# A change to a kernel

A Trainium2 kernel in raw Bass. Each change is traced through the code before it is run; then its result is given, and at the end why.

## The inputs

From the reference program:

~~~python
D_MODEL = 2048
BATCH = 1
SEQ = 256
DEPTH = 1
CHUNK = 64
D_MIX = D_MODEL
D_LRU = D_MIX // 2
D_POOL = D_MIX - D_LRU
LRU_HEADS = 16
LRU_HEAD_DIM = D_LRU // LRU_HEADS
CONV_WIDTH = 4
LRU_C = 8.0
POOL_WINDOWS = (2, 4, 8, 16)
POOL_GROUPS = len(POOL_WINDOWS)
POOL_GROUP_DIM = D_POOL // POOL_GROUPS
D_FF = ((8 * D_MODEL + 3 * 256 - 1) // (3 * 256)) * 256
N_MOD = 6
EPS = 1e-6
RET_HEADS = 4
RET_HEAD_DIM = 256
RET_WIDTH = RET_HEADS * RET_HEAD_DIM
RET_CHUNK = 128
RET_ROPE_THETA = 10000.0
MOBA_HEADS = 8
MOBA_HEAD_DIM = 128
MOBA_WIDTH = MOBA_HEADS * MOBA_HEAD_DIM
MOBA_BLOCK = 256
MOBA_TOPK = 3
MOBA_Q_CHUNK = 64
ROPE_THETA = 500000.0
ROT_DIM = MOBA_HEAD_DIM // 4
D_FF_2 = 5632
CONV_WIDTH_2 = 3
IN_SIZES = (RET_WIDTH, RET_WIDTH, RET_WIDTH, RET_WIDTH,
            MOBA_WIDTH, MOBA_WIDTH, MOBA_WIDTH,
            D_MODEL, D_MODEL)
IN_TOTAL = sum(IN_SIZES)
_drawn_inputs = setup_inputs
def setup_inputs(seed=0):
    out = dict(first_inputs(seed))
    for name, value in second_inputs(seed + 1).items():
        if name != "x":
            out[name + "_2"] = value
    return out
def setup_inputs(seed=0):
    import zlib
    import numpy as np
    out = dict(_drawn_inputs(seed))
    spreads = {}
    factors = {'g_norm_mix': 3.073,
     'b_conv': 3.804,
     'b_rg_a': 8.0,
     'b_rg_i': 8.0,
     'g_norm_ffn': 3.075,
     'ret_norm_w_2': 3.356,
     'conv_b_2': 8.0}
    for name, (base, spread) in spreads.items():
        noise = np.random.default_rng([zlib.crc32(name.encode()), seed]).standard_normal(out[name].shape)
        drawn = base * np.exp(spread * noise) if base else spread * noise
        out[name] = __import__('jax').numpy.asarray(drawn.astype(out[name].dtype))
    for name, factor in factors.items():
        out[name] = (out[name] * factor).astype(out[name].dtype)
    return out
~~~

## The kernel

This version passes the check below. Parts that the changes do not touch are left out, as marked.

~~~python
from contextlib import ExitStack
import concourse.bass as bass
import concourse.mybir as mybir
import numpy as np
F32 = mybir.dt.float32
F32R = mybir.dt.float32r
ACT = mybir.ActivationFunctionType
ALU = mybir.AluOpType
AX = mybir.AxisListType
P = 128
T = 256
D = 2048
DB = D // P
SLAB = 256
CHUNKS = 4
KT = DB // CHUNKS
RAW = 8
RING = 4
EPS = 1e-6
D_LRU = D // 2
LRU_HEAD = 64
LB = D_LRU // P
# ... lines 23 to 27 left out
N_MOD = 6
# ... lines 29 to 34 left out
IN_SLABS = (2 * D_LRU + D_LRU) // SLAB
OUT_SLABS = D // SLAB
# ... lines 37 to 71 stand in the diff
PARAMS = {}
_at = 0
for _name, _rows in (
    ("c", DB), ("b_ada", N_MOD * DB), ("g_norm_mix", DB), ("w_conv", CONV * LB), ("b_conv", LB), ("b_rg_a", LB),
# ... lines 76 to 79 left out
    PARAMS[_name] = (_at, _rows)
    _at += _rows
N_PARAMS = _at
class Steps:
    def __init__(self):
        self.base, self.done = 0, 0
# ... lines 86 to 90 left out
        self.base, self.done = self.outer + i * per, 0
    def leave(self, turns):
        assert self.done == self.per, (self.done, self.per)
        self.base, self.done = self.outer + turns * self.per, 0
def build(nc, dram, out):
    ctx = ExitStack()
    def at(name, shape, offset, dt=F32):
        return nc.alloc_sbuf_tensor_at(name, shape, dt, offset=offset)
    top = 16512
    def place(size):
        nonlocal top
        where, top = top, top + size
        return where
    raw = at("raw", [P, RAW, KT, SLAB], place(RAW * KT * SLAB * 4))
    split = at("split", [P, RING, KT, 2, SLAB], place(RING * KT * 2 * SLAB * 4), F32R)
    H_AT = place(DB * 2 * T * 4)
    h_s = at("h_s", [P, DB, 2, T], H_AT, F32R)
    MID = place(DB * 2 * T * 4)
# ... lines 109 to 112 left out
    val4 = at("val4", [P, 4, T], val_at)
    par = at("par", [P, N_PARAMS], place(N_PARAMS * 4))
    mod = at("mod", [P, N_MOD * DB], place(N_MOD * DB * 4))
# ... lines 116 to 122 stand in the diff
    lam_p = at("lam_p", [P, LB], place(32))
    lam_8 = at("lam_8", [P, LB], place(32))
    lam_n8 = at("lam_n8", [P, LB], place(32))
# ... lines 126 to 130 left out
    SSQ = place(2048)
    ssq = at("ssq", [P, 2, T], SSQ)
    RSTD = place(1024)
    rstd = at("rstd", [P, T], RSTD)
    F = place(0)
    mid_s = at("mid_s", [P, DB, 2, T], MID, F32R)
# ... lines 137 to 140 left out
    gate_i = at("gate_i", [P, LB, T], MID + 24576)
    qk_r = at("qk_r", [P, RET_HEADS, 2, 2, T], MID)
    o_r = at("o_r", [P, LB, 2, T], MID, F32R)
# ... lines 144 to 152 stand in the diff
    lru_t = at("lru_t", [P, LB, T], F + 28672)
    xc = at("xc", [P, LB, T], F + 36960)
# ... lines 155 to 171 left out
    ssq_gf = at("ssq_gf", [P, 2, T], F + 20480)
    rstd_h = at("rstd_h", [P, T], F + 47360)
# ... lines 174 to 177 left out
    assert F + 49504 <= nc.sbuf_usable_end, (F + 49504, nc.sbuf_usable_end)
    def col(name, k=0, n=1):
        a = PARAMS[name][0] + k
# ... lines 181 to 186 stand in the diff
    hi_ready = sem("hi_ready")
    lo_ready = sem("lo_ready")
# ... lines 189 to 192 left out
    x_loaded = sem("x_loaded")
    side_loaded = sem("side_loaded")
# ... lines 195 to 208 stand in the diff
    ssq_added = sem("ssq_added")
    gf_squared = sem("gf_squared")
# ... lines 211 to 213 left out
    ssq_summed = sem("ssq_summed")
    var_ready = sem("var_ready")
    std_ready = sem("std_ready")
    norm_t = sem("norm_t")
    norm_hi = sem("norm_hi")
    h_ready = sem("h_ready")
# ... lines 220 to 224 left out
    gates_read = sem("gates_read")
# ... lines 226 to 267 left out
    S_IN = 0
    S_OUT = S_IN + IN_SLABS
    S_FFN = S_OUT + OUT_SLABS
# ... lines 271 to 277 left out
        S, pairs = first, 0
# ... lines 279 to 283 left out
        for first in (S_FFN, S_FFN2):
# ... lines 285 to 290 left out
    def _(sp):
        sp.dma_start(par[:, :], dram["params"]).then_inc(params_loaded, 16)
        def load(pair, c, src, kt=KT):
            if not (isinstance(pair, int) and pair == 0):
                sp.wait_ge(lo_ready, 2 * CHUNKS * pair + c - RAW + 1)
            sp.dma_start(raw[:, c, 0:kt, :].rearrange("p k n -> p (k n)"), src).then_inc(raw_loaded[c], 16)
# ... lines 297 to 320 stand in the diff
            elif S < S_FFN:
                src = dram["w_out"][S - S_OUT, c]
            else:
                src = (dram["w_ffn_gate"], dram["w_ffn_up"])[S % 2][(S - S_FFN) // 2, c]
# ... lines 325 to 346 left out
        for j in range(4):
            sp.wait_ge(out_ready, j + 1)
            sp.dma_start(out.rearrange("(b p) t -> p b t", p=P)[:, 4 * j:4 * j + 4, :], out_t[:, 4 * j:4 * j + 4, :])\
              .then_inc(stored, 16)
        sp.wait_ge(stored, 64)
# ... lines 352 to 357 stand in the diff
        pool.memset(pool_x[:, :, 0:WPAD], 0.0).then_inc(constants, 1)
        pool.memset(pool_a[:, :, 0:WPAD], 0.0).then_inc(constants, 1)
        for n in range(16):
# ... lines 361 to 367 stand in the diff
                    .then_inc(side_loaded, 16)
        pool.wait_ge(chunk_used, CHUNKS * S_FFN)
        pool.dma_start(rope_r[:, :, :], dram["rope_r"]).then_inc(tables_loaded, 16)
        pool.dma_start(rope_m[:, :, :], dram["rope_m"]).then_inc(tables_loaded, 16)
        pool.dma_start(decay[:, :, :], dram["decay"]).then_inc(tables_loaded, 16)
        pool.dma_start(cmask[:, :], dram["cmask"]).then_inc(tables_loaded, 16)
        pool.dma_start(perm[:, :], dram["perm"]).then_inc(tables_loaded, 16)
    @block.tensor
    def _(pe):
        def slab(S, s, acts, kt=KT, guard=None, tok=False, rides=False, after=None):
            if not (isinstance(S, int) and S < 2):
                pe.wait_ge(evacuated, evac_count_of(S) - 1)
            for c in range(CHUNKS):
                if guard is not None:
# ... lines 382 to 388 stand in the diff
            pe.wait_ge(lo_ready, G + 1)
            for k in range(kt):
                start, stop = first and k == 0, last and k == kt - 1
                for b in range(2):
                    if tok:
                        pe.matmul(ps[:, s, b, :], acts[:, k0 + k, 0, b * P:(b + 1) * P],
                                  split[:, slot, k, :, :].rearrange("p h n -> p (h n)"), start=start, stop=False)
                        mm = pe.matmul(ps[:, s, b, 0:SLAB], acts[:, k0 + k, 1, b * P:(b + 1) * P],
                                       split[:, slot, k, 0, :], start=False, stop=stop)
                    else:
                        pe.matmul(ps[:, s, b, :], split[:, slot, k, 0, b * P:(b + 1) * P],
                                  acts[:, k0 + k, :, :].rearrange("p h t -> p (h t)"), start=start, stop=False)
                        mm = pe.matmul(ps[:, s, b, 0:T], split[:, slot, k, 1, b * P:(b + 1) * P],
                                       acts[:, k0 + k, 0, :], start=False, stop=stop)
            mm.then_inc(chunk_used, 1)
# ... lines 404 to 463 stand in the diff
                pe.wait_ge(side_loaded, 16 * 5)
            if q >= 1:
                pe.wait_ge(gates_read, q)
            for b in range(2):
                blk = 2 * q + b
                pe.matmul(pm[b][:, 0:T], rg_a[:, blk, :], xc[:, blk, :], start=True, stop=True)
                mm = pe.matmul(pm[b][:, T:2 * T], rg_i[:, blk, :], xc[:, blk, :], start=True, stop=True)
# ... lines 471 to 481 stand in the diff
            slab(S_IN + q, q % 2, h_s, guard=normed(0) if q == 0 else None, rides=True)
# ... lines 483 to 491 left out
        def ffn(first, k_h, n_sq, h_s, mid_s, n_in=None):
# ... lines 493 to 609 left out
        ffn(S_FFN2, 3, 4, mid_s, h_s, n_in=3)
    @block.scalar
    def _(act):
        def convert(pair, s, c, kt=KT):
            G = 2 * CHUNKS * pair + CHUNKS * s + c
            act.wait_ge(raw_loaded[CHUNKS * s + c], 16 * (pair + 1))
            if not (isinstance(pair, int) and G < RING):
                act.wait_ge(chunk_used, G - RING + 1)
            act.activation(split[:, c, 0:kt, 0, :], raw[:, CHUNKS * s + c, 0:kt, :], ACT.Copy).then_inc(hi_ready, 1)
        def copy_low(E, s, used):
# ... lines 620 to 622 left out
            act.activation(low[:, s, :, :], ps[:, s, :, T:2 * T], ACT.Copy).then_inc(low_copied, 1)
        offset = [0]
        def turn(pair, s, mid=None, kt_next=KT):
# ... lines 626 to 632 left out
            S = 2 * pair + s
            copy_low(S + offset[0], s, CHUNKS * S + CHUNKS)
# ... lines 635 to 649 stand in the diff
                k_h, dst, gains = pre
                for b in range(2 * j, 2 * j + 2):
                    act.activation(dst[:, b, 0, :], x_t[:, b, :], ACT.Copy, scale=gains[:, b:b + 1]).then_inc(norm_hi, 1)
                if k_h == 2:
                    for b in range(2):
                        sq = act.activation(sq_gf[:, j % 2, b, :], x_t[:, 2 * j + b, :], ACT.Square,
                                            scale=col("g_norm_final", 2 * j + b))
                    sq.then_inc(gf_squared, 1)
            act.activation(val[:, j % 2, :, :], x_t[:, 2 * j:2 * j + 2, :], ACT.Square).then_inc(squared, 1)
        def root(n):
            act.wait_ge(var_ready, n + 1)
# ... lines 661 to 677 stand in the diff
                act.wait_ge(ssq_added, j - 1)
            act.activation(val[:, j % 2, :, :], x_t[:, 2 * j:2 * j + 2, :], ACT.Square).then_inc(squared, 1)
# ... lines 680 to 687 stand in the diff
                blk = 2 * q + b
                act.activation(gate_r[:, blk, :], pm[b][:, 0:T], ACT.Sigmoid, bias=col("b_rg_a", blk))
                last = act.activation(gate_i[:, blk, :], pm[b][:, T:2 * T], ACT.Sigmoid, bias=col("b_rg_i", blk))
            last.then_inc(gates_read, 1)
        def lru_decay(half):
            if half == 0:
                act.wait_ge(lam_ready, 1)
                act.wait_ge(gates_read, 4)
                act.wait_ge(conv_ready, 4)
            for blk in range(4 * half, 4 * half + 4):
                act.activation(lru_t[:, blk, :], gate_r[:, blk, :], ACT.Tanh, scale=lam_n8[:, blk:blk + 1])
            for blk in range(4 * half, 4 * half + 4):
                last = act.activation(gate_r[:, blk, :], gate_r[:, blk, :], ACT.Exp, scale=lam_8[:, blk:blk + 1])
# ... lines 701 to 707 stand in the diff
                    lru_decay(q - 5)
# ... lines 709 to 723 left out
        def y_high(j):
            act.wait_ge(y_full, j + 1)
            act.activation(mid_s[:, LB + 2 * j:LB + 2 * j + 2, 0, :], xc[:, 2 * j:2 * j + 2, :], ACT.Copy).then_inc(y_hi, 1)
        def pool_high(g):
            act.wait_ge(pool_mm, g + 1)
# ... lines 729 to 735 stand in the diff
            turn(q // 2, q % 2, mid=first_mid(q))
        gelu(3)
        y_high(3)
        for q in range(OUT_SLABS):
# ... lines 740 to 746 stand in the diff
        def ffn(first, n_sq, pre=None):
            for g, gu, n, down, kt, pairs in groups(first):
                def hidden_pair(i, kt_next=KT, mid=None):
                    pair = i + gu // 2
                    def up_mid(c):
                        if c == 0 and first == S_FFN:
                            act.wait_ge(evacuated, pair * 2 + 1)
                            act.activation(val[:, 0, :, :], val[:, 0, :, :], ACT.Silu).then_inc(act_done, 1)
                        elif c == 0:
                            act.wait_ge(val_ready, i + (pairs + 1))
                            act.activation(conv_o[:, 0, :, :], conv_o[:, 0, :, :], ACT.Silu).then_inc(act_done, 1)
                        if mid is not None:
                            mid(2 * i + 1, c)
                    turn(pair, 0, mid=mid and (lambda c: mid(2 * i, c)))
                    turn(pair, 1, mid=up_mid, kt_next=kt_next)
                done = 0
# ... lines 763 to 769 stand in the diff
                with act.Fori(done, n - 1) as i:
                    hidden_pair(i)
                hidden_pair(n - 1, kt)
# ... lines 773 to 863 left out
    def _(dve):
        steps = Steps()
        def own(ins):
            ins.then_inc(dve_step, 1)
            dve.wait_ge(dve_step, steps.next())
        def convert(pair, s, c, kt=KT):
            G = 2 * CHUNKS * pair + CHUNKS * s + c
            dve.wait_ge(hi_ready, G + 1)
            dve.tensor_tensor(split[:, c, 0:kt, 1, :], raw[:, CHUNKS * s + c, 0:kt, :],
                              split[:, c, 0:kt, 0, :].bitcast(F32), ALU.subtract).then_inc(lo_ready, 1)
        def evacuate(E, s, dst, scale=None):
# ... lines 875 to 885 left out
            ins.then_inc(evacuated, 1)
            dve.wait_ge(evacuated, E + 1)
        offset = [0]
        def turn(pair, s, dst, mid=None, kt_next=KT, scale=None):
            for c in range(CHUNKS):
                if s == 0:
                    convert(pair, 1, c, kt_next)
                else:
                    convert(pair + 1, 0, c, kt_next)
# ... lines 895 to 936 stand in the diff
                dve.tensor_copy(ssq[:, :, :], val[:, 0, :, :]).then_inc(ssq_added, 1)
            else:
                dve.wait_ge(ssq_added, OUT_SLABS * n + j)
# ... lines 940 to 948 stand in the diff
        def inverse(n):
            dve.wait_ge(std_ready, n + 1)
            own(dve.reciprocal(rstd[:, :], rstd[:, :]))
# ... lines 952 to 976 stand in the diff
                if gate is None:
                    ins = dve.tensor_tensor(xs, xs, dst_val[:, b, :], ALU.add)
                else:
                    ins = dve.scalar_tensor_tensor(out=xs, in0=dst_val[:, b, :],
                                                   scalar=mod[:, gate * DB + 2 * k + b:gate * DB + 2 * k + b + 1],
                                                   in1=xs, op0=ALU.mult, op1=ALU.add)
            return ins
        dve.wait_ge(params_loaded, 16)
        dve.wait_ge(c_ready, 1)
# ... lines 986 to 998 stand in the diff
        dve.wait_ge(lam_exp, 1)
        own(dve.tensor_scalar(lam_z[:, :], lam_e[:, :], 2.0, None, ALU.add))
# ... lines 1001 to 1007 left out
        own(dve.scalar_tensor_tensor(out=lam_p[:, :], in0=lam_p[:, :], scalar=1.0, in1=lam_z[:, :],
                                     op0=ALU.add, op1=ALU.mult))
        own(dve.tensor_scalar(lam_e[:, :], lam, 0.0, None, ALU.min))
        own(dve.scalar_tensor_tensor(out=lam_z[:, :], in0=lam_p[:, :], scalar=-2.0, in1=lam_e[:, :],
# ... lines 1012 to 1030 stand in the diff
                for b in range(2):
                    blk = 2 * q + b
                    src = xr_pad[:, blk, tap:tap + T]
                    w = col("w_conv", tap * LB + blk)
                    if j == 0:
                        ins = dve.tensor_scalar(xc[:, blk, :], src, w, col("b_conv", blk), ALU.mult, ALU.add)
                    else:
                        ins = dve.scalar_tensor_tensor(out=xc[:, blk, :], in0=src, scalar=w, in1=xc[:, blk, :],
# ... lines 1039 to 1041 left out
            ins.then_inc(conv_ready, 1)
# ... lines 1043 to 1065 left out
        def y_low(j):
            dve.wait_ge(y_hi, j + 1)
            dve.tensor_tensor(mid_s[:, LB + 2 * j:LB + 2 * j + 2, 1, :], xc[:, 2 * j:2 * j + 2, :],
                              mid_s[:, LB + 2 * j:LB + 2 * j + 2, 0, :].bitcast(F32), ALU.subtract).then_inc(y_ready, 1)
        def windows(g):
# ... lines 1071 to 1078 left out
            for b in range(2):
                ins = dve.tensor_tensor(val[:, g % 2, b, 0:w - 1], head[:, b, :], inv_n[:, 0:w - 1], ALU.mult)
# ... lines 1081 to 1086 left out
            dve.wait_ge(pooled, g + 1)
# ... lines 1088 to 1100 stand in the diff
                    input_gate(q - 6)
                if c == 1 and q in (8, 9):
# ... lines 1103 to 1105 left out
                if c == 1 and q >= 9:
                    gated(q - 9)
# ... lines 1108 to 1114 stand in the diff
                dst = xr_pad[:, 2 * q:2 * q + 2, PAD:]
            elif q < 8:
# ... lines 1117 to 1125 left out
        def pre_low(pre, j):
            k_h, dst, gains = pre
            for b in range(2 * j, 2 * j + 2):
                dve.wait_ge(norm_hi, DB * k_h + b + 1)
                dve.scalar_tensor_tensor(out=dst[:, b, 1, :], in0=x_t[:, b, :], scalar=gains[:, b:b + 1],
                                         in1=dst[:, b, 0, :].bitcast(F32), op0=ALU.mult, op1=ALU.subtract).then_inc(h_ready, 1)
# ... lines 1132 to 1141 left out
        def residual_turn(S, k, gate, n_norm, pair, s, kt_next=KT, mid=None, last=False, pre=None):
# ... lines 1143 to 1172 left out
                    gained(k)
        def out_mid(q):
# ... lines 1175 to 1189 stand in the diff
                tap = CONV_2 - 1 - j
                for b in range(2):
                    src = up_pad[:, s, b, tap:tap + T]
# ... lines 1193 to 1195 left out
                    if j == 0:
                        bias = par[:, bass.ds(k + PARAMS["conv_b_2"][0], 1)]
# ... lines 1198 to 1203 left out
        def ffn(first, n_sq, gate, mid_s=mid_s, pre=None):
            scale = rstd if first == S_FFN2 else None
            for g, gu, n, down, kt, pairs in groups(first):
                h0 = (first == S_FFN2) * (FB // 2) + pairs
                def hidden_pair(i, kt_next=KT, mid=None):
                    pair = i + gu // 2
                    h = i + h0
                    if first == S_FFN:
                        turn(pair, 0, val[:, 0, :, :], mid=mid and (lambda c: mid(2 * i, c)))
                        turn(pair, 1, val[:, 1, :, :], mid=mid and (lambda c: mid(2 * i + 1, c)), kt_next=kt_next)
                        a, b = val[:, 0, :, :], val[:, 1, :, :]
                    else:
                        turn(pair, 0, up_pad[:, 0, :, PAD_2:], mid=mid, scale=scale)
                        conv_2(0, i + pairs).then_inc(val_ready, 1)
                        turn(pair, 1, up_pad[:, 1, :, PAD_2:], kt_next=kt_next, scale=scale)
                        own(conv_2(1, i + pairs))
                        a, b = conv_o[:, 0, :, :], conv_o[:, 1, :, :]
                    dve.wait_ge(act_done, h + 1 + act_before)
                    hid = (lambda part: mid_s[:, 2 * i:2 * i + 2, part, :]) if isinstance(i, int) else \
                        (lambda part: mid_s[:, bass.ds(i * 2, 2), part, :])
                    dve.tensor_tensor(hid(0), a, b, ALU.mult)
                    own(dve.tensor_tensor(b, a, b, ALU.mult))
                    dve.tensor_tensor(hid(1), b, hid(0).bitcast(F32), ALU.subtract).then_inc(mid_ready, 1)
                act_before = 0 if first == S_FFN else 4 + 16
                done = 0
                if first == S_FFN and g == 0:
# ... lines 1230 to 1236 stand in the diff
                        if c == 2:
                            variance(3)
                        if c == 3:
                            inverse(3)
                    done = 1
# ... lines 1242 to 1248 left out
                if g == 0 and gate is not None:
                    dve.wait_ge(mod_ready, ADA_PARTS)
# ... lines 1251 to 1269 left out
        ffn(S_FFN, 2, 5, pre=(2, h_s, gain))
# ... lines 1271 to 1415 left out
        ffn(S_FFN2, 4, None, mid_s=h_s)
# ... lines 1417 to 1450 left out
    rows = [a[name].reshape(-1, P) for name in PARAMS]
# ... lines 1452 to 1470 left out
        at = 0
# ... lines 1472 to 1480 left out
    dram = {k[3:]: nc.dram_tensor(k, v.shape, F32, kind="ExternalInput").ap() for k, v in arrays.items()}
# ... lines 1482 to 1485 left out
~~~

## The check

Each version is built for the chip and then run in the instruction-level simulator with its race detector on. The run must end, and the outputs must be finite and agree with the reference within bounds. A version can fail by a data race, a semaphore race, a deadlock, NaN or inf, wrong values, a read of memory that it has not written, or a refusal by the build. The simulator fills memory that was never written with NaN and refuses most reads of bytes that still belong to an earlier tile.

## Change 1, to the kernel above

~~~diff
--- before.py
+++ after.py
@@ -37,35 +37,24 @@
 IN2_SLABS = (4 * 1024 + 3 * 1024 + 2 * D) // SLAB
 ADA_COLS = 1024
 ADA_PARTS = N_MOD * D // ADA_COLS
-ADA_FIRST = 4
-ADA_RING = 8
-RIDE_RING = 5
+ADA_FIRST = ADA_PARTS - 1
+RIDE_PARTS = range(ADA_FIRST, ADA_PARTS)
+ADA_ORDER = (2, 0, 3, 1, 4, 5, 8, 6, 9, 7, 10, 11)
+PIECES = DB // 2
+EARLY = 4
+EARLY_RING = 5
+LATE_RING = 3
 def _rides():
-    at = {S: ([0, 1, 2, 3], []) for S in range(5)}
-    at.update({5: ([0, 1, 2, 3], [3]), 6: ([0, 1, 2, 3], [1, 2, 3])})
-    for S in range(7, 19):
-        at[S] = ([0, 1, 2, 3], [3] if (S - 7) % 3 < 2 else [2, 3])
-    for S in range(20, 30):
-        at[S] = ([0, 1, 2] if S % 5 < 4 else [0, 1, 2, 3], [])
-    return [(S, c, engine) for S, chunks in sorted(at.items()) for c in range(CHUNKS)
-            for engine, mine in zip(("vector", "tensor"), chunks) if c in mine]
+    at = []
+    for n in range(EARLY, ADA_PARTS):
+        if n < 10:
+            at += [12 * (n - EARLY) + d for d in (0, 1, 2, 4, 5, 6, 8, 9)]
+        else:
+            at += [CHUNKS * 20 + 20 * (n - 10) + 2 * d for d in range(PIECES)]
+    return at
 RIDE_AT = _rides()
-RIDE_SLABS = RIDE_AT[-1][0] + 1
-RIDE_PARTS = range(ADA_FIRST, ADA_PARTS)
-assert len(RIDE_AT) == len(RIDE_PARTS) * DB
-def _pieces(part, engine=None):
-    first = (part - ADA_FIRST) * DB
-    return [p for p in range(first, first + DB) if engine in (None, RIDE_AT[p][2])]
-TURN_AT = {part: max(RIDE_AT[_pieces(part)[-1]][0] + 1, 5) for part in RIDE_PARTS}
-def _counts():
-    done = {"vector": ADA_FIRST * DB, "tensor": 0}
-    piece_count, part_count = {}, {}
-    for piece, (_, _, engine) in enumerate(RIDE_AT):
-        done[engine] += 1
-        piece_count[piece] = done[engine]
-        part_count[ADA_FIRST + piece // DB] = done["vector"]
-    return piece_count, part_count
-PIECE_COUNT, PART_COUNT = _counts()
+LAST_RIDE = {n: RIDE_AT[PIECES * (n - EARLY) + PIECES - 1] for n in range(EARLY, ADA_PARTS)}
+RIDE_SLABS = (LAST_RIDE[ADA_PARTS - 1] + 3) // CHUNKS + 1
 IN_ORDER = [*range(0, 4), *range(8, 12), *range(4, 8)]
 IN2_ORDER = [*range(16, 28), *range(0, 16), *range(28, 44)]
 V_SLABS = [*range(8, 12), *range(20, 24)]
@@ -116,7 +105,7 @@
     ident = at("ident", [P, P], place(P * 4))
     ones = at("ones", [P, P], place(P * 4))
     gain = at("gain", [P, DB], place(DB * 4))
-    c_act = at("c_act", [P, DB], place(DB * 4))
+    sel = at("sel", [P, 2], place(32))
     lam_e = at("lam_e", [P, LB], place(32))
     lam_z = at("lam_z", [P, LB], place(32))
     lam_q = at("lam_q", [P, LB], place(32))
@@ -144,9 +133,10 @@
     v_r = at("v_r", [P, 2, 1024], MID + 16384)
     g_r = at("g_r", [P, LB, T], MID + 24576)
     sig_m = at("sig_m", [P, DB, T], MID + 16384)
-    acc = at("acc", [P, 2, ADA_COLS], F)
-    ride = at("ride", [P, RIDE_RING, ADA_COLS], F + 8192)
-    ada = at("ada", [P, ADA_RING, ADA_COLS], H_AT)
+    ride = at("ride", [P, LATE_RING, 2, ADA_COLS], F)
+    ride_2 = at("ride_2", [P, EARLY_RING - LATE_RING, 2, ADA_COLS], MID + 16384)
+    row = at("row", [P, 512], F + 24576)
+    c_pad = at("c_pad", [P, DB, 32], F + 26624)
     w_pool = at("w_pool_sb", [P, 4, 2, 256], MID + 8192)
     PAD = CONV - 1
     xr_pad = at("xr_pad", [P, LB, PAD + T], F + 28672)
@@ -181,6 +171,8 @@
         return par[:, a:a + n]
     ps = ctx.enter_context(nc.psum_tensor("ps", [P, 2, 2, 512], F32))
     pm = [ctx.enter_context(nc.psum_tensor(f"pm{k}", [P, 512], F32)) for k in range(4)]
+    def ada_slot(slot):
+        return ride[:, slot, :, :] if slot < LATE_RING else ride_2[:, slot - LATE_RING, :, :]
     def sem(name):
         return ctx.enter_context(nc.semaphore(name))
     raw_loaded = [sem(f"raw_loaded{k}") for k in range(RAW)]
@@ -195,14 +187,11 @@
     tables_loaded = sem("tables_loaded")
     ident_loaded = sem("ident_loaded")
     constants = sem("constants")
-    ada_loaded = [sem(f"ada_loaded{k}") for k in range(ADA_RING)]
-    ride_loaded = [sem(f"ride_loaded{k}") for k in range(RIDE_RING)]
+    ada_loaded = [sem(f"ada_loaded{k}") for k in range(EARLY_RING)]
     c_ready = sem("c_ready")
-    ada_added = sem("ada_added")
     ada_multiplied = sem("ada_multiplied")
+    row_copied = sem("row_copied")
     ada_turned = sem("ada_turned")
-    row_copied = sem("row_copied")
-    row_turned = sem("row_turned")
     mod_ready = sem("mod_ready")
     squared = sem("squared")
     x_updated = sem("x_updated")
@@ -297,24 +286,24 @@
         def chunk(w, slab, c):
             return w[bass.ds(slab, 1), c].rearrange("a p n -> p (a n)")
         sp.dma_start(x_t[:, :, :], dram["x_fm"].rearrange("(b p) t -> p b t", p=P)).then_inc(x_loaded, 16)
-        for part in range(ADA_FIRST):
-            for k in range(DB):
-                if part * DB + k >= ADA_RING:
-                    sp.wait_ge(ada_added, part * DB + k - ADA_RING + 1)
-                sp.dma_start(ada[:, k % ADA_RING, :], dram["w_ada"][k * P:(k + 1) * P, part * ADA_COLS:(part + 1) * ADA_COLS])\
-                  .then_inc(ada_loaded[k % ADA_RING], 16)
+        def load_ada(slot, n, i):
+            part = ADA_ORDER[n]
+            rows = slice(2 * i * P, 2 * i * P + 2 * P)
+            src = dram["w_ada"][rows, part * ADA_COLS:(part + 1) * ADA_COLS] if part < ADA_FIRST else \
+                dram["w_ada_late"][rows, part - ADA_FIRST]
+            sp.dma_start(ada_slot(slot), src.rearrange("(k p) n -> p k n", p=P)).then_inc(ada_loaded[slot], 16)
+        for piece in range(EARLY * PIECES):
+            if piece >= EARLY_RING:
+                sp.wait_ge(ada_multiplied, piece - EARLY_RING + 1)
+            load_ada(piece % EARLY_RING, piece // PIECES, piece % PIECES)
         for c in range(2 * CHUNKS):
             load(0, c, dram["w_in"][c // CHUNKS, c % CHUNKS])
         done_pairs = -(-(RIDE_SLABS * CHUNKS + RAW) // (2 * CHUNKS))
         for G in range(RAW, done_pairs * 2 * CHUNKS):
-            for piece, (S, c, _) in enumerate(RIDE_AT):
-                if CHUNKS * S + c == G - RAW:
-                    part, k, last = ADA_FIRST + piece // DB, piece % DB, piece - RIDE_RING
-                    if last >= 0:
-                        sp.wait_ge(ada_added if RIDE_AT[last][2] == "vector" else ada_multiplied, PIECE_COUNT[last])
-                    sp.dma_start(ride[:, piece % RIDE_RING, :],
-                                 dram["w_ada_late"][k * P:(k + 1) * P, part - ADA_FIRST])\
-                      .then_inc(ride_loaded[piece % RIDE_RING], 16)
+            for r, at in enumerate(RIDE_AT):
+                if at == G - RAW:
+                    sp.wait_ge(ada_multiplied, EARLY * PIECES + max(r - LATE_RING + 1, 0))
+                    load_ada(r % LATE_RING, EARLY + r // PIECES, r % PIECES)
             S, c = G // CHUNKS, G % CHUNKS
             if S < S_OUT:
                 src = dram["w_in"][S, c]
@@ -352,6 +341,12 @@
     @block.gpsimd
     def _(pool):
         pool.memset(ones[:, :], 1.0).then_inc(constants, 1)
+        pool.memset(sel[:, :], 0.0).then_inc(constants, 1)
+        pool.memset(c_pad[:, :, :], 0.0).then_inc(constants, 1)
+        for h in range(2):
+            pool.wait_ge(constants, 3 + h)
+            pool.memset(sel[64 * h:64 * h + 64, h:h + 1], 1.0).then_inc(constants, 1)
+        pool.wait_ge(constants, 5)
         pool.memset(rg_a[:, :, :], 0.0).then_inc(constants, 1)
         pool.memset(rg_i[:, :, :], 0.0).then_inc(constants, 1)
         pool.memset(xr_pad[:, :, 0:PAD], 0.0).then_inc(constants, 1)
@@ -361,7 +356,7 @@
             pool.memset(inv_n[:, n:n + 1], 1.0 / (n + 1)).then_inc(constants, 1)
         pool.dma_start(ident[:, :], dram["ident"]).then_inc(ident_loaded, 16)
         pool.dma_start(w_pool[:, :, :, :], dram["w_pool"].rearrange("g (k p) n -> p g k n", p=P)).then_inc(side_loaded, 16)
-        pool.wait_ge(constants, 3)
+        pool.wait_ge(constants, 7)
         for w, sb in ((dram["w_rg_a"], rg_a), (dram["w_rg_i"], rg_i)):
             for k in range(2):
                 pool.dma_start(sb[64 * k:64 * k + 64, :, 64 * k:64 * k + 64], w[k].rearrange("h i j -> i h j"))\
@@ -382,7 +377,7 @@
                     guard(c)
                 multiply(CHUNKS * S + c, c, s, acts, c * kt, kt, c == 0, c == CHUNKS - 1, tok)
                 if rides:
-                    multiply_rides(S, c)
+                    ride_along(CHUNKS * S + c)
                 if after is not None:
                     after(c)
         def multiply(G, slot, s, acts, k0, kt, first, last, tok=False):
@@ -404,60 +399,60 @@
         offset = [0]
         def evac_count_of(S):
             return S + offset[0]
-        def turn_ada(part, parity, added):
-            pe.wait_ge(ada_added, added)
-            for j in range(8):
-                mm = pe.matmul(pm[3][:, 8 * parity + j:8 * parity + j + 1], acc[:, parity, j * P:(j + 1) * P],
-                               ones[:, 0:1], start=True, stop=True)
+        def multiply_ada(n, i, slot, times):
+            if i == 0 and n > 0:
+                pe.wait_ge(row_copied, n)
+            pe.wait_ge(ada_loaded[slot], 16 * times)
+            piece = ada_slot(slot)
+            for e in range(2):
+                for h in range(2):
+                    g = 32 * (2 * h + e)
+                    if ADA_ORDER[n] < ADA_FIRST:
+                        moving = piece[:, e, 512 * h:512 * h + 512]
+                    else:
+                        moving = piece[:, e, :].rearrange("q (p j) -> q j p", j=8)[:, 4 * h:4 * h + 4, :]
+                    mm = pe.matmul(pm[2][g:g + 32, :], c_pad[:, 2 * i + e, :], moving,
+                                   start=(i == 0), stop=(i == PIECES - 1))
+            mm.then_inc(ada_multiplied, 1)
+        def turn_ada(n):
+            pe.wait_ge(row_copied, n + 1)
+            if n >= 1:
+                pe.wait_ge(mod_ready, n)
+            for j in range(4):
+                mm = pe.matmul(pm[3][:, 2 * j:2 * j + 2], row[:, j * P:(j + 1) * P], sel[:, :], start=True, stop=True)
             mm.then_inc(ada_turned, 1)
-        def row_free(part):
-            if part == ADA_FIRST:
-                pe.wait_ge(gates_read, 4)
-            else:
-                pe.wait_ge(row_copied, part - ADA_FIRST)
-        def multiply_rides(S, c):
-            for piece, at in enumerate(RIDE_AT):
-                if at == (S, c, "tensor"):
-                    part, slot = ADA_FIRST + piece // DB, piece % RIDE_RING
-                    first = piece == _pieces(part, "tensor")[0]
-                    if first:
-                        row_free(part)
-                    pe.wait_ge(ride_loaded[slot], 16 * (piece // RIDE_RING + 1))
-                    for j in range(2):
-                        mm = pe.matmul(pm[j][0:1, :], c_act[:, piece % DB:piece % DB + 1], ride[:, slot, j * 512:(j + 1) * 512],
-                                       start=first, stop=False)
-                    mm.then_inc(ada_multiplied, 1)
-            for part in RIDE_PARTS:
-                if (TURN_AT[part], 1) == (S, c):
-                    if not _pieces(part, "tensor"):
-                        row_free(part)
-                    pe.wait_ge(ada_added, PART_COUNT[part])
-                    for j in range(2):
-                        mm = pe.matmul(pm[j][0:1, :], ones[:, 0:1], acc[:, part % 2, j * 512:(j + 1) * 512],
-                                       start=not _pieces(part, "tensor"), stop=True)
-                    mm.then_inc(ada_turned, 1)
+        def ride_along(G):
+            for r, at in enumerate(RIDE_AT):
+                if at == G:
+                    slot = r % LATE_RING
+                    before = len(range(slot, EARLY * PIECES, EARLY_RING))
+                    multiply_ada(EARLY + r // PIECES, r % PIECES, slot, before + r // LATE_RING + 1)
+            for n, at in LAST_RIDE.items():
+                if at + 2 == G:
+                    turn_ada(n)
         def sum_squares(n):
             pe.wait_ge(ssq_added, OUT_SLABS * (n + 1))
             if n == 2:
                 pe.wait_ge(gf_added, OUT_SLABS)
-                pe.matmul(pm[2][:, T:2 * T], ones[:, :], ssq_gf[:, 0, :], start=True, stop=False)
-                pe.matmul(pm[2][:, T:2 * T], ones[:, :], ssq_gf[:, 1, :], start=False, stop=True)
-            pe.matmul(pm[2][:, 0:T], ones[:, :], ssq[:, 0, :], start=True, stop=False)
-            pe.matmul(pm[2][:, 0:T], ones[:, :], ssq[:, 1, :], start=False, stop=True).then_inc(ssq_summed, 1)
+                pe.matmul(pm[1][:, T:2 * T], ones[:, :], ssq_gf[:, 0, :], start=True, stop=False)
+                pe.matmul(pm[1][:, T:2 * T], ones[:, :], ssq_gf[:, 1, :], start=False, stop=True)
+            pe.matmul(pm[1][:, 0:T], ones[:, :], ssq[:, 0, :], start=True, stop=False)
+            pe.matmul(pm[1][:, 0:T], ones[:, :], ssq[:, 1, :], start=False, stop=True).then_inc(ssq_summed, 1)
         def normed(k, n=None):
             def guard(c):
                 if n is not None and c == 2:
                     sum_squares(n)
                 pe.wait_ge(h_ready, DB * k + KT * (c + 1))
             return guard
-        pe.wait_ge(constants, 1)
+        pe.wait_ge(constants, 5)
         pe.wait_ge(c_ready, 1)
-        for part in range(ADA_FIRST):
-            if part == 0:
-                sum_squares(0)
-            if part >= 2:
-                pe.wait_ge(mod_ready, part - 1)
-            turn_ada(part, part % 2, (part + 1) * DB)
+        for n in range(EARLY):
+            for i in range(PIECES):
+                piece = n * PIECES + i
+                multiply_ada(n, i, piece % EARLY_RING, piece // EARLY_RING + 1)
+                if (n, i) == (0, 4):
+                    sum_squares(0)
+            turn_ada(n)
         def gates(q):
             pe.wait_ge(conv_ready, q + 1)
             if q == 0:
@@ -471,11 +466,13 @@
             mm.then_inc(gates_mm, 1)
         def pool_product(g):
             pe.wait_ge(pooled, g + 1)
-            if g >= 1:
+            if g == 0:
+                pe.wait_ge(gates_read, 4)
+            else:
                 pe.wait_ge(pool_ready, g)
             for b in range(2):
                 for k in range(2):
-                    mm = pe.matmul(pm[2][:, b * T:(b + 1) * T], w_pool[:, g, k, b * P:(b + 1) * P],
+                    mm = pe.matmul(pm[0][:, b * T:(b + 1) * T], w_pool[:, g, k, b * P:(b + 1) * P],
                                    val[:, g % 2, k, :], start=(k == 0), stop=(k == 1))
             mm.then_inc(pool_mm, 1)
         for q in range(IN_SLABS):
@@ -635,15 +632,15 @@
         def last_turn(pair, s):
             S = 2 * pair + s
             copy_low(S + offset[0], s, CHUNKS * S + CHUNKS)
-        def turn_rows(S, c):
-            for i, part in enumerate(RIDE_PARTS):
-                if (TURN_AT[part], 1) == (S, c):
-                    act.wait_ge(ada_turned, part + 1)
-                    for j in range(2):
-                        row = act.activation(acc[0:1, part % 2, j * 512:(j + 1) * 512], pm[j][0:1, :], ACT.Copy)
-                    row.then_inc(row_copied, 1)
-                    act.wait_ge(row_copied, i + 1)
-                    act.dma_start(mod[:, part * 8:(part + 1) * 8], acc[0:1, part % 2, :]).then_inc(row_turned, 16)
+        def copy_row(n):
+            act.wait_ge(ada_multiplied, PIECES * (n + 1))
+            if n >= 1:
+                act.wait_ge(ada_turned, n)
+            act.activation(row[:, :], pm[2][:, :], ACT.Copy).then_inc(row_copied, 1)
+        def copy_rides(S, c):
+            for n, at in LAST_RIDE.items():
+                if at + 1 == CHUNKS * S + c:
+                    copy_row(n)
         def square(n, j, pre=None):
             act.wait_ge(x_updated, OUT_SLABS * (n - 1) + j + 1)
             if pre is not None:
@@ -661,17 +658,17 @@
             if n == 2:
                 act.activation(rstd_h[:, :], rstd_h[:, :], ACT.Sqrt)
             act.activation(rstd[:, :], rstd[:, :], ACT.Sqrt).then_inc(std_ready, 1)
-        def norm(n, k, shift, convert_first=False):
-            if n > 0:
-                root(n)
+        def norm_block(k, shift, b):
+            act.wait_ge(norm_t, DB * k + b + 1)
+            act.activation(h_s[:, b, 0, :], val4[:, b % 4, :], ACT.Identity,
+                           bias=mod[:, shift * DB + b:shift * DB + b + 1]).then_inc(norm_hi, 1)
+        def norm(n, k, shift):
+            root(n)
             for b in range(DB):
-                act.wait_ge(norm_t, DB * k + b + 1)
-                act.activation(h_s[:, b, 0, :], val4[:, b % 4, :], ACT.Identity,
-                               bias=mod[:, shift * DB + b:shift * DB + b + 1]).then_inc(norm_hi, 1)
-                if convert_first and b in (3, 7, 11):
-                    convert(0, 0, (b + 1) // 4)
+                norm_block(k, shift, b)
         act.wait_ge(params_loaded, 16)
-        act.activation(c_act[:, :], col("c", 0, DB), ACT.Silu).then_inc(c_ready, 1)
+        act.wait_ge(constants, 3)
+        act.activation(c_pad[:, :, 0], col("c", 0, DB), ACT.Silu).then_inc(c_ready, 1)
         act.wait_ge(x_loaded, 16)
         for j in range(OUT_SLABS):
             if j >= 2:
@@ -680,8 +677,17 @@
         root(0)
         act.wait_ge(lam_abs, 1)
         act.activation(lam_e[:, :], lam_p[:, :], ACT.Exp, scale=-1.0).then_inc(lam_exp, 1)
+        copy_row(0)
+        copy_row(1)
+        for b in range(LB):
+            norm_block(0, 0, b)
+        copy_row(2)
         convert(0, 0, 0)
-        norm(0, 0, 0, convert_first=True)
+        copy_row(3)
+        for b in range(LB, DB):
+            norm_block(0, 0, b)
+            if b in (8, 11, 14):
+                convert(0, 0, (b - 5) // 3)
         def sigmoids(q):
             act.wait_ge(gates_mm, q + 1)
             for b in range(2):
@@ -701,7 +707,7 @@
             last.then_inc(decays, 1)
         def first_mid(q):
             def mid(c):
-                turn_rows(S_IN + q, c)
+                copy_rides(S_IN + q, c)
                 if c == 0 and 2 <= q <= 5:
                     sigmoids(q - 2)
                 if c == 2 and q in (5, 6):
@@ -729,7 +735,7 @@
             if g == 1:
                 act.wait_ge(mult_sq, 2)
             for b in range(2):
-                ins = act.activation(mid_s[:, 2 * g + b, 0, :], pm[2][:, b * T:(b + 1) * T], ACT.Copy,
+                ins = act.activation(mid_s[:, 2 * g + b, 0, :], pm[0][:, b * T:(b + 1) * T], ACT.Copy,
                                      scale=col("ls_pool", 2 * g + b))
             ins.then_inc(pool_hi, 1)
         for q in range(IN_SLABS):
@@ -740,7 +746,7 @@
             def mid(c):
                 if c == 0 and q >= 1:
                     square(1, q - 1)
-                turn_rows(S_OUT + q, c)
+                copy_rides(S_OUT + q, c)
             turn((S_OUT + q) // 2, q % 2, mid)
         square(1, OUT_SLABS - 1)
         norm(1, 1, 3)
@@ -763,7 +769,7 @@
                 if first == S_FFN and g == 0:
                     done = (RIDE_SLABS + 2 - S_FFN) // 2
                     for i in range(done):
-                        hidden_pair(i, mid=lambda slab, c: turn_rows(S_FFN + slab, c))
+                        hidden_pair(i, mid=lambda slab, c: copy_rides(S_FFN + slab, c))
                 elif g == 0:
                     done = 1
                     hidden_pair(0, mid=lambda slab, c: root(3) if (slab, c) == (0, 2) else None)
@@ -895,42 +901,16 @@
                 if mid is not None:
                     mid(c)
             evacuate(2 * pair + s + offset[0], s, dst, scale)
-        def add_ada(part, k, first, piece, loaded, times, added):
-            sums = acc[:, part % 2, :]
-            dve.wait_ge(loaded, 16 * times)
-            if first:
-                if part >= ADA_FIRST + 2:
-                    dve.wait_ge(row_turned, 16 * (part - 1 - ADA_FIRST))
-                elif part >= 2:
-                    dve.wait_ge(ada_turned, part - 1)
-                dve.tensor_scalar(sums, piece, c_act[:, k:k + 1], None, ALU.mult).then_inc(ada_added, 1)
-            else:
-                dve.wait_ge(ada_added, added - 1)
-                dve.scalar_tensor_tensor(out=sums, in0=piece, scalar=c_act[:, k:k + 1], in1=sums,
-                                         op0=ALU.mult, op1=ALU.add).then_inc(ada_added, 1)
-        def add_first(part, k):
-            slot = k % ADA_RING
-            add_ada(part, k, k == 0, ada[:, slot, :], ada_loaded[slot], part * (DB // ADA_RING) + (k // ADA_RING + 1),
-                    part * DB + k + 1)
-        def finish_rows(S):
-            for i, part in enumerate(RIDE_PARTS):
-                if TURN_AT[part] + 1 == S:
-                    dve.wait_ge(row_turned, 16 * (i + 1))
-                    dve.tensor_tensor(mod[:, part * 8:part * 8 + 8], mod[:, part * 8:part * 8 + 8],
-                                      col("b_ada", part * 8, 8), ALU.add).then_inc(mod_ready, 1)
-        def add_rides(S, c):
-            if c == 0 and S != S_FFN:
-                finish_rows(S)
-            for piece, at in enumerate(RIDE_AT):
-                if at == (S, c, "vector"):
-                    part, slot = ADA_FIRST + piece // DB, piece % RIDE_RING
-                    add_ada(part, piece % DB, piece == _pieces(part, "vector")[0], ride[:, slot, :], ride_loaded[slot],
-                            piece // RIDE_RING + 1, PIECE_COUNT[piece])
-        def finish_ada(part, parity):
-            dve.wait_ge(ada_turned, part + 1)
-            a = PARAMS["b_ada"][0]
-            dve.tensor_tensor(mod[:, part * 8:part * 8 + 8], pm[3][:, 8 * parity:8 * parity + 8],
-                              par[:, part * 8 + a:part * 8 + a + 8], ALU.add).then_inc(mod_ready, 1)
+        def finish_ada(n):
+            part = ADA_ORDER[n]
+            dve.wait_ge(ada_turned, n + 1)
+            dve.tensor_tensor(mod[:, part * 8:part * 8 + 8].rearrange("p (h j) -> p h j", h=2),
+                              pm[3][:, 0:8].rearrange("p (j h) -> p h j", h=2),
+                              col("b_ada", part * 8, 8).rearrange("p (h j) -> p h j", h=2), ALU.add).then_inc(mod_ready, 1)
+        def finish_rides(S, c):
+            for n, at in LAST_RIDE.items():
+                if at + 3 == CHUNKS * S + c:
+                    finish_ada(n)
         def add_squares(n, j):
             dve.wait_ge(squared, OUT_SLABS * n + j + 1)
             if j == 0:
@@ -940,9 +920,9 @@
                 dve.tensor_tensor(ssq[:, :, :], ssq[:, :, :], val[:, j % 2, :, :], ALU.add).then_inc(ssq_added, 1)
         def variance(n):
             dve.wait_ge(ssq_summed, n + 1)
-            var = dve.tensor_scalar(rstd[:, :], pm[2][:, 0:T], 1.0 / D, EPS, ALU.mult, ALU.add)
+            var = dve.tensor_scalar(rstd[:, :], pm[1][:, 0:T], 1.0 / D, EPS, ALU.mult, ALU.add)
             if n == 2:
-                own(dve.tensor_scalar(rstd_h[:, :], pm[2][:, T:2 * T], 1.0 / D, None, ALU.mult))
+                own(dve.tensor_scalar(rstd_h[:, :], pm[1][:, T:2 * T], 1.0 / D, None, ALU.mult))
                 var = dve.scalar_tensor_tensor(out=rstd_h[:, :], in0=rstd[:, :], scalar=EPS, in1=rstd_h[:, :],
                                                op0=ALU.mult, op1=ALU.add)
             var.then_inc(var_ready, 1)
@@ -952,25 +932,22 @@
         def inv_rms(n):
             variance(n)
             inverse(n)
-        def norm(n, k, shift, convert_first=False):
-            if n > 0:
-                inv_rms(n)
+        def norm(k, shift, blocks, after=lambda b: None):
             def lo(b):
                 dve.wait_ge(norm_hi, DB * k + b + 1)
                 dve.scalar_tensor_tensor(out=h_s[:, b, 1, :], in0=val4[:, b % 4, :],
                                          scalar=mod[:, shift * DB + b:shift * DB + b + 1],
                                          in1=h_s[:, b, 0, :].bitcast(F32), op0=ALU.add, op1=ALU.subtract).then_inc(h_ready, 1)
-            for b in range(DB):
+            for b in blocks:
                 if b >= 4:
                     dve.wait_ge(h_ready, DB * k + b - 3)
                 dve.scalar_tensor_tensor(out=val4[:, b % 4, :], in0=x_t[:, b, :], scalar=gain[:, b:b + 1],
                                          in1=rstd[:, :], op0=ALU.mult, op1=ALU.mult).then_inc(norm_t, 1)
-                if b >= 1:
+                if b > blocks[0]:
                     lo(b - 1)
-                if convert_first and b in (4, 8, 12):
-                    convert(0, 0, b // 4)
-            lo(DB - 1)
-            dve.wait_ge(h_ready, DB * (k + 1))
+                after(b)
+            lo(blocks[-1])
+            dve.wait_ge(h_ready, DB * k + blocks[-1] + 1)
         def residual(S, gate, k, dst_val):
             for b in range(2):
                 xs = x_t[:, 2 * k + b, :]
@@ -986,13 +963,7 @@
         dve.wait_ge(x_loaded, 16)
         for j in range(OUT_SLABS):
             add_squares(0, j)
-        for k in range(DB):
-            add_first(0, k)
         inv_rms(0)
-        for k in range(DB):
-            add_first(1, k)
-            if k == 4:
-                finish_ada(0, 0)
         lam = col("lru_lambda", 0, LB)
         dve.scalar_tensor_tensor(out=lam_p[:, :], in0=lam, scalar=-1.0, in1=lam, op0=ALU.mult, op1=ALU.max)\
            .then_inc(lam_abs, 1)
@@ -1012,19 +983,24 @@
                                      op0=ALU.mult, op1=ALU.add))
         own(dve.tensor_scalar(lam_8[:, :], lam_z[:, :], LRU_C, None, ALU.mult))
         dve.tensor_scalar(lam_n8[:, :], lam_z[:, :], -LRU_C, None, ALU.mult).then_inc(lam_ready, 1)
-        for part in range(2, ADA_FIRST):
-            for k in range(DB):
-                add_first(part, k)
-                if k == 4:
-                    finish_ada(part - 1, 1 - part % 2)
+        def modulated_gain(scale, name, first, n):
+            own(dve.scalar_tensor_tensor(out=gain[:, first:first + n], in0=mod[:, scale * DB + first:scale * DB + first + n],
+                                         scalar=1.0, in1=col(name, first, n), op0=ALU.add, op1=ALU.mult))
+        def first_converts(b):
+            if b in (9, 12, 15):
+                convert(0, 0, (b - 6) // 3)
+        finish_ada(0)
+        finish_ada(1)
+        dve.wait_ge(mod_ready, 2)
+        modulated_gain(1, "g_norm_mix", 0, LB)
+        norm(0, 0, range(LB))
+        finish_ada(2)
+        dve.wait_ge(mod_ready, 3)
+        modulated_gain(1, "g_norm_mix", LB, LB)
         convert(0, 0, 0)
-        finish_ada(ADA_FIRST - 1, 1)
+        finish_ada(3)
         dve.wait_ge(mod_ready, 4)
-        def modulated_gain(scale, name):
-            own(dve.scalar_tensor_tensor(out=gain[:, :], in0=mod[:, scale * DB:(scale + 1) * DB], scalar=1.0,
-                                         in1=col(name, 0, DB), op0=ALU.add, op1=ALU.mult))
-        modulated_gain(1, "g_norm_mix")
-        norm(0, 0, 0, convert_first=True)
+        norm(0, 0, range(LB, DB), first_converts)
         def conv(q):
             for j in range(CONV):
                 tap = CONV - 1 - j
@@ -1088,13 +1064,13 @@
         def pool_low(g):
             dve.wait_ge(pool_hi, g + 1)
             for b in range(2):
-                ins = dve.scalar_tensor_tensor(out=mid_s[:, 2 * g + b, 1, :], in0=pm[2][:, b * T:(b + 1) * T],
+                ins = dve.scalar_tensor_tensor(out=mid_s[:, 2 * g + b, 1, :], in0=pm[0][:, b * T:(b + 1) * T],
                                                scalar=col("ls_pool", 2 * g + b), in1=mid_s[:, 2 * g + b, 0, :].bitcast(F32),
                                                op0=ALU.mult, op1=ALU.subtract)
             ins.then_inc(pool_ready, 1)
         def first_mid(q):
             def mid(c):
-                add_rides(S_IN + q, c)
+                finish_rides(S_IN + q, c)
                 if c == 0 and q in (6, 7):
                     multiplier(q - 6)
                 if c == 2 and q in (6, 7):
@@ -1108,7 +1084,7 @@
                 if c == 3 and q >= 9:
                     y_low(q - 9)
             return mid
-        dve.wait_ge(constants, 22)
+        dve.wait_ge(constants, 26)
         own(dve.memset(pool_b[:, :, 0:WPAD], 0.0))
         for q in range(IN_SLABS):
             if q < 4:
@@ -1175,15 +1151,15 @@
             def mid(c):
                 if c == 0 and q == 0:
                     y_low(3)
-                add_rides(S_OUT + q, c)
+                finish_rides(S_OUT + q, c)
             return mid
         dve.wait_ge(mod_ready, 6)
         for q in range(OUT_SLABS):
             residual_turn(S_OUT + q, q, 2, 1, (S_OUT + q) // 2, q % 2, mid=out_mid(q))
-        finish_rows(S_FFN)
         dve.wait_ge(mod_ready, 10)
-        modulated_gain(4, "g_norm_ffn")
-        norm(1, 1, 3)
+        modulated_gain(4, "g_norm_ffn", 0, DB)
+        inv_rms(1)
+        norm(1, 3, range(DB))
         def conv_2(s, i):
             base = s * FB
             for j in range(CONV_2):
@@ -1230,7 +1206,7 @@
                     done = (RIDE_SLABS + 2 - S_FFN) // 2
                     for i in range(done):
                         def mid(slab, c):
-                            add_rides(S_FFN + slab, c)
+                            finish_rides(S_FFN + slab, c)
                         hidden_pair(i, mid=mid)
                 elif g == 0:
                     def mid(c):
~~~

### Trace

1. Hunks in order.
- Constants: `ADA_PARTS`=12, `ADA_FIRST`=11, `PIECES`=8, `EARLY`=4, rings 5 and 3, new `RIDE_AT`, `LAST_RIDE`.
- `c_act` becomes `sel` [P,2].
- `acc`, `ada` go; `ride` (F, 24576 B), `ride_2` (MID+16384, 16384 B), `row` (F+24576..26624), `c_pad` (F+26624..28672) come.
- `ada_slot` helper.
- Semaphores: five `ada_loaded`; `ada_added`, `row_turned`, `ride_loaded` go.
- SP: early ring and rides through `load_ada`.
- Pool: memsets of `sel`, `c_pad`; `constants` counts move.
- PE: `multiply_ada` into `pm[2]`, `turn_ada` into `pm[3]`, `sum_squares` to `pm[1]`, `pool_product` to `pm[0]`.
- ACT: `copy_row`, Silu into `c_pad[:, :, 0]`, split norm, `pool_high` on `pm[0]`.
- DVE: `finish_ada`, `variance` on `pm[1]`, split norm, `pool_low` on `pm[0]`, `constants` 26.

2. `constants`. Increments: ones 1, sel 2, c_pad 3, sel halves 4 and 5, rg_a 6, rg_i 7, three pads 10, sixteen `inv_n` 26. Old total 22 plus 4 gives 26; old wait 3 becomes 7. Can the wait for 3 be met by a later increment? `pool.wait_ge(constants, 3 + h)` holds the fourth memset until three have landed, so ACT's `wait_ge(constants, 3)` covers `c_pad`. `pool.wait_ge(constants, 5)` fences the sel halves before rg_a, so PE's wait for 5 is exact.

3. Layout. `c_pad` ends at F+28672, where `xr_pad` starts. Do `ride_2` and its neighbours collide? `ride_2` spans MID+16384..32768 and covers `gate_i` at MID+24576. It is used only by early pieces (rides take `r % LATE_RING`). `gate_i` is written after `gates_mm`, which PE increments after all early matmuls; the Trainium skill, PSUM — Partial Sum Buffer, says matmuls complete in program order. `w_pool` at MID+8192 is 8192 B and ends at MID+16384. `ssq_gf` at F+20480 and `sq_gf` belong to the down slabs of the first FFN, after the last ride. The addresses of `rg_a`, `rg_i`, `pool_x`, `x_t`, `val` are left out. Old `ride` reached F+8192+20480 = F+28672 with a like lifetime, so the F footprint is unchanged; the `ride_2` range is new early use.

4. Early ring. Piece 5 waits `ada_multiplied` ≥ 1 and reuses slot 0; piece 31 uses slot 1, waits 27, which is piece 26, slot 1. PE waits `16 * (piece // 5 + 1)`: piece 31 waits 112, the seventh load of slot 1 (1,6,…,31). One DMA per slot semaphore is in flight at a time.

5. Rides. `RIDE_AT`: n=4 gives 0,1,2,4,5,6,8,9; n=9 gives 60..69; n=10 gives 80..94; n=11 gives 100..114. `RIDE_SLABS` = 117//4+1 = 30. `before` is 7, 7, 6 for slots 0, 1, 2. r=0 waits 32 on SP (all early pieces) and 16·8 on PE; r=3 waits 33, that is r=0, slot 0; r=63 uses slot 0, waits 93, PE waits 16·(7+22)=464. Does SP block a raw load that PE needs? Ride `at` is issued before raw chunk `at+8`; it waits a ride three places back, at an earlier chunk whose loads were issued. r=0 follows the eight raw loads of pair 0, and early pieces need no raw chunk. No cycle forms.

6. `pm[2]` accumulation. Groups g = 0, 32, 64, 96 sit in four quadrants, each full bank width, M=32, N=512. Each has `start=(i == 0)`. The same page says the start flag clears bits only on the quadrants written, so the four groups are independent. All use row tile 0 with differing column tiles, which may share a bank. The part-11 moving pattern is [128, 4, 128] with step 8, 512 columns, dim 0 untouched.

7. Values. `c_pad` column 0 holds silu(c), columns 1–31 are zero, so partition g holds the sum over k ≡ e (mod 2) for half h, others zero. `sel[0:64,0]` adds partitions 0 and 32 (h=0), `sel[64:128,1]` adds 64 and 96. `pm[3][p, 2j+h]` is feature 512h+128j+p, block 4h+j; the DVE view `"p (j h) -> p h j"` against `"p (h j) -> p h j"` puts it in column 4h+j. For part 11, position (j,p) of half h is stored column 8p+4h+j. The old path copied row element 8p+j to `mod[p, j]`, so the same layout results. Is `w_ada_late` indexed rightly? `part - ADA_FIRST` = 0 must name part 11; host lines 1452–1470 are left out, as is whether they use `RIDE_PARTS`, a name the change keeps and nothing printed uses.

8. Row handshake. `multiply_ada(n,0)` waits `row_copied` ≥ n, freeing `pm[2]`. `copy_row(n)` waits `ada_multiplied` ≥ 8(n+1) and `ada_turned` ≥ n, freeing `row`. `turn_ada(n)` waits `row_copied` ≥ n+1 and `mod_ready` ≥ n, so DVE has left `pm[3]`. Every bank has one engine at a time.

9. Early order, for deadlock. PE: part 0 pieces 0–4, `sum_squares(0)` (needs only squares), turn 0, turn 1 (needs `finish_ada(0)`). DVE reaches it after `inv_rms(0)` and `lam_exp`, both issued by ACT before `copy_row(0)`. Norm blocks 0–7 need parts 2 and 0 (scale columns 16–23, shift 0–7), covered by `mod_ready` 2. `copy_row(2)` follows those blocks. ACT `convert(0,0,0)` waits raw 0, issued after piece 31, which waits piece 26 of n=3; that needs `row_copied` 3 and `mod_ready` 2, both earlier. `copy_row(3)` precedes DVE's `finish_ada(3)`, after its `convert`. Converts: ACT b=8,11,14 give 1,2,3; DVE b=9,12,15 give 1,2,3, each after the ACT block it follows. At b=8 the `val4` slot 0 reuse waits `h_ready` 5; `lo(7)` ended the first call with a wait for 8. ACT's bias reads follow `norm_t`, which follows `mod_ready` 4.

10. Late turns. n=4: last ride 9, ACT copies at 10, PE turns after 11, DVE finishes at 12; next part starts at 12. ACT's mid at (2,2) waits PE chunk 9, which needs converts issued one slab earlier. DVE at (3,0) waits PE chunk 11, needing `h_ready` and `evacuated` of slab 0. `mod_ready` 6 (parts 4, 5) arrives at chunk 24, before slab 12; 10 arrives at 72, before slab 20, with parts 8, 9, 6, 7. n=11 finishes at 117, slab 29, inside `done` = 6 pairs; PE's `rides` flag in `ffn` is left out.

11. Moved banks. `pm[1]` is read by `variance(0)` before any `h_ready`, hence before `gates(0)`. `gates` keeps its own `gates_read` wait. `pool_product(0)` now waits `gates_read` 4 before writing `pm[0]`; later ones wait `pool_ready`, and `pool_low` waits `pool_hi`, so ACT and DVE do not overlap. `sum_squares(1)` comes long after the sigmoids, through `gates_read` 4. Later users of `pm[1]` in the second layer are left out.

12. Weighing. No printed line shows a fault. The riskiest new access is ACT's `copy_row` between PE's writes of `pm[2]` and reads of `row`, closed by `pe.wait_ge(row_copied, n)` and `act.wait_ge(ada_turned, n)`. Remaining doubt lies in unseen addresses under `ride_2`, the host layout and builder acceptance of the partition-96 output. A pass is expected.

Verdict before the run: it passes the check (chance of passing: 70 in 100).

### Result

The version passed the check. It also gave the right result on a Trainium2 chip.

## Why change 1 passed

A near version failed with a data race:

~~~text
RaceCondition: Serialization hazard (Pool instruction with Q7 core 4 writing SBUF partitions 64-79 then Pool instruction with Q7 core 0 writing SBUF partitions 64-79): the earlier instruction is Pool instruction #7 and engine Pool is only synchronized with Pool instructions through #6 when the current instruction issues; two Q7 cores both reading, or both writing, the same 16 SBUF partitions at the same time can corrupt data and hang the Pool engine (seen on trn2 hardware). Make the Pool engine wait for the earlier instruction's completion before it issues the current one.
Earlier instruction:
[cut]
~~~

From that version to this one:

~~~diff
--- before.py
+++ after.py
@@ -344,7 +344,8 @@
         pool.memset(sel[:, :], 0.0).then_inc(constants, 1)
         pool.memset(c_pad[:, :, :], 0.0).then_inc(constants, 1)
-        pool.wait_ge(constants, 2)
         for h in range(2):
+            pool.wait_ge(constants, 3 + h)
             pool.memset(sel[64 * h:64 * h + 64, h:h + 1], 1.0).then_inc(constants, 1)
+        pool.wait_ge(constants, 5)
         pool.memset(rg_a[:, :, :], 0.0).then_inc(constants, 1)
         pool.memset(rg_i[:, :, :], 0.0).then_inc(constants, 1)
@@ -416,9 +417,8 @@
         def turn_ada(n):
             pe.wait_ge(row_copied, n + 1)
-            if n >= 2:
-                pe.wait_ge(mod_ready, n - 1)
+            if n >= 1:
+                pe.wait_ge(mod_ready, n)
             for j in range(4):
-                a = 8 * (n % 2) + 2 * j
-                mm = pe.matmul(pm[3][:, a:a + 2], row[:, j * P:(j + 1) * P], sel[:, :], start=True, stop=True)
+                mm = pe.matmul(pm[3][:, 2 * j:2 * j + 2], row[:, j * P:(j + 1) * P], sel[:, :], start=True, stop=True)
             mm.then_inc(ada_turned, 1)
         def ride_along(G):
@@ -903,8 +903,8 @@
             evacuate(2 * pair + s + offset[0], s, dst, scale)
         def finish_ada(n):
-            part, a = ADA_ORDER[n], 8 * (n % 2)
+            part = ADA_ORDER[n]
             dve.wait_ge(ada_turned, n + 1)
             dve.tensor_tensor(mod[:, part * 8:part * 8 + 8].rearrange("p (h j) -> p h j", h=2),
-                              pm[3][:, a:a + 8].rearrange("p (j h) -> p h j", h=2),
+                              pm[3][:, 0:8].rearrange("p (j h) -> p h j", h=2),
                               col("b_ada", part * 8, 8).rearrange("p (h j) -> p h j", h=2), ALU.add).then_inc(mod_ready, 1)
         def finish_rides(S, c):
~~~

The most fragile place is the Pool setup of `sel`, where partial memsets stand among full-partition ones. The message states the rule: two Q7 cores writing the same 16 SBUF partitions at once can corrupt data and hang the Pool engine on trn2. The Trainium skill, GPSIMD Engine Reference, agrees that consecutive Pool instructions form no barrier between cores.

Cores are counted from the operand's start partition. In `pool.memset(sel[64 * h:64 * h + 64, h:h + 1], 1.0)` with h=1 the start is 64, so core 0 writes partitions 64-79. In a full 128-partition memset, core 4 writes them. Different tensors do not help, because the hazard is per partition group.

The near version had only `pool.wait_ge(constants, 2)`. The full-partition memsets of `ones`, `sel` and `c_pad` bring the count to 3, so one of them could still be running. The message gives the earlier instruction only as #7, one past the last one synchronized (#6). The wait for 2 accounts for `ones` and `sel`, so the pair is the `c_pad` memset (core 4) against the h=1 memset (core 0).

This version waits `pool.wait_ge(constants, 3 + h)`: at h=1 the count is 4, so all three full memsets and the h=0 half have completed. `pool.wait_ge(constants, 5)` then holds `rg_a`'s memset, where core 4 again writes 64-79, until the h=1 half ends; a version lacking only that line was not run.

The trace in hindsight. Step 2 decided it, but for an incomplete cause. It found `pool.wait_ge(constants, 3 + h)` and `pool.wait_ge(constants, 5)` and read them as making the ACT and PE waits exact. It never raised the hazard of cores 4 and 0 on partitions 64-79, which those lines close. Step 9 holds one slip: `inv_rms(0)` is DVE's work, not ACT's; what ACT issues before `copy_row(0)` is the `root(0)` that it waits for. The order that the step derives still holds. Steps 3, 7, 10 and 11 rested on left-out lines: addresses under `ride_2`, the host layout of `w_ada_late`, the `rides` flag in `ffn`, and later `pm[1]` users. The pass settles these for the check, along with the build's acceptance of the partition-96 output; the chip run also gave the right result.

To carry over. When a change adds a Pool instruction whose operand starts at a partition other than 0, count the Q7 cores from that start. Check that a wait or an explicit drain on the Pool engine covers each neighbouring Pool write in which a different core writes the same 16 partitions, before and after it, even when they write different tensors.
